# A change to a kernel

A Trainium2 kernel in Tile. Each change is traced through the code before it is run; then its result is given, and at the end why.

## The inputs

From the reference program:

~~~python
D_MODEL = 1024
BATCH = 1
SEQ = 1024
DEPTH = 1
CHUNK = 64
MIX_WIDTH = D_MODEL
CONV_CH = MIX_WIDTH // 2
CONV_WIDTH = 31
CONV_GROUPS = 8
HGRN_WIDTH = MIX_WIDTH - CONV_CH
HGRN_HEADS = 4
HGRN_DK = HGRN_WIDTH // HGRN_HEADS
HGRN_DV = HGRN_WIDTH // HGRN_HEADS
IN_COLS = 2 * CONV_CH + 4 * HGRN_WIDTH
D_FF = 4 * D_MODEL
RMS_EPS = 1e-6
GN_EPS = 1e-5
kernel_name = "hymba_conformer_hgrn2_adaln_block"
_first_inputs = setup_inputs
_narrow_inputs = setup_inputs
~~~

The reference program's inputs, by name, type and shape:

~~~text
x: float32 [1, 1024, 1024]
c: float32 [1, 1024]
w_ada: float32 [1, 1024, 6144]
b_ada: float32 [1, 6144]
lb_logits: float32 [2, 512]
g_pre_mix: float32 [1, 1024]
w_in: float32 [1, 1024, 3072]
b_in: float32 [1, 3072]
w_dw: float32 [1, 31, 512]
b_dw: float32 [1, 512]
gn_gain: float32 [1, 512]
gn_bias: float32 [1, 512]
g_hgrn_out: float32 [1, 512]
w_out: float32 [1, 1024, 1024]
g_post_mix: float32 [1, 1024]
g_pre_ffn: float32 [1, 1024]
w_up: float32 [1, 1024, 4096]
w_down: float32 [1, 4096, 1024]
g_post_ffn: float32 [1, 1024]
~~~

## The kernel

This version passes the check below. Parts that the changes do not touch are left out, as marked.

~~~python
from contextlib import ExitStack
import concourse.bass as bass
import concourse.tile as tile
from concourse import mybir
from concourse._compat import with_exitstack
F32 = mybir.dt.float32
F32R = mybir.dt.float32r
U32 = mybir.dt.uint32
BF16 = mybir.dt.bfloat16
AF = mybir.ActivationFunctionType
ALU = mybir.AluOpType
AX = mybir.AxisListType
P = 128
T = 1024
D = 1024
KT = D // P
NT = T // P
TAPS = 31
PADW = TAPS - 1
FF = 4096
NFF = FF // P
GRP = 2
POOL_TAPS = 8
NSLOT = 53
V_C, V_GPM, V_SHM, V_SCM, V_SHF, V_SCF = 0, 8, 16, 24, 32, 40
V_BIN, V_BDW, V_GNG, V_GNB, V_GHG, V_LB0, V_LB1, V_GPF, V_WDW = 48, 72, 76, 80, 84, 88, 92, 96, 104
V_N = V_WDW + 4 * TAPS
MASKED = (1, 2, 4, 8)
M_N = 128 + 64 * len(MASKED)
FIRST = (12, 8, 16)
NEAR = 1.0
MODS_AT = 4
EARLY, LATE = (0, 4, 1, 5, 2, 6), (3, 7)
ORDER = (4, 0, 13, 9, 17, 5, 1, 20, 14, 10, 18, 6, 2, 21, 15, 11, 19, 7, 3, 22, 23)
class Slots:
    def __init__(self, pool, n):
        self.pool, self.free = pool, list(range(n))
    def new(self, dtype=F32):
        return Slot(self, self.free.pop(0), dtype)
    def pair(self):
        return self.new(F32R), self.new(F32R)
class Slot:
    def __init__(self, owner, i, dtype):
        self.owner, self.i = owner, i
        t = owner.pool.tile([P, 1024], dtype, tag=f"s{i}", name=f"s{i}", bufs=1)
        if dtype == F32:
            self.f = t
        else:
            self.r = t
    def release(self):
        self.owner.free.append(self.i)
class Ring:
    def __init__(self, slots, n, dtype=F32):
        self.items = [slots.new(dtype) for _ in range(n)]
        self.k = self.back = 0
    def free(self):
        return self.k - self.back < len(self.items)
    def next(self):
        assert self.free()
        self.k += 1
        return self.items[(self.k - 1) % len(self.items)]
    def give(self, n=1):
        self.back += n
    def release(self):
        assert self.k == self.back
        for s in self.items:
            s.release()
def free_size(ap):
    n = 1
    for d in ap.shape[1:]:
        n *= d
    return n
class Banks:
    def __init__(self, weave, n):
        self.weave, self.n, self.used = weave, n, []
    def free(self):
        return len(self.used) < self.n or self.used[-self.n][1] <= self.weave.now + 0.2
    def take(self, t):
        self.used = self.used[1 - self.n:] + [[t, 1e9]]
        return t
    def done(self, t, key):
        for u in self.used:
            if u[0] is t:
                u[1] = self.weave.t[key]
class Marks:
    def __init__(self, weave):
        self.weave, self.t = weave, {}
    def put(self, name, key):
        self.t[name] = self.weave.t[key]
    def __call__(self, *names):
        return all(n in self.t and self.t[n] <= self.weave.now for n in names)
class Weave:
    def __init__(self):
        self.t = dict(PE=0.0, V=0.0, A=0.0, G=0.0, S=0.0)
        self.sides = []
    @property
    def now(self):
        return self.t["PE"]
    def spend(self, key, us):
        self.t[key] = max(self.t[key], self.now) + us
    def engine(self, eng, key, fixed, per):
        weave = self
        class Timed:
            def __getattr__(self, name):
                op = getattr(eng, name)
                def call(*a, **k):
                    o = a[0] if a else k["out"]
                    weave.spend(key, fixed + per(name) * free_size(o))
                    return op(*a, **k)
                return call
        return Timed()
    def after(self, key, extra=0.15):
        return max(self.t[key], self.now) + extra
    def idle(self, key, backlog):
        return lambda: self.t[key] - self.now < backlog
    def add(self, stream, rank=1):
        self.sides.append([0.0, rank, stream])
        self.sides.sort(key=lambda s: s[1])
        return stream
    def ready(self, due):
        return due() if callable(due) else due <= self.now
    def poll(self):
        progress = True
        while progress:
            progress = False
            for s in list(self.sides):
                if self.ready(s[0]):
                    progress = True
                    try:
                        s[0] = next(s[2])
                        if s[0] is None:
                            s[0] = self.now
                    except StopIteration:
                        self.sides.remove(s)
                    break
    def wait(self, due):
        self.poll()
        while not self.ready(due):
            times = [s[0] for s in self.sides if not callable(s[0])] + ([] if callable(due) else [due])
            times += [self.now + 0.1] * any(callable(d) for d in [due] + [s[0] for s in self.sides])
            times = [x for x in times if x > self.now]
            assert times and self.now < 1e5
            self.t["PE"] = min(times)
            self.poll()
    def run(self, main):
        for due in main:
            if due is None:
                self.poll()
            else:
                self.wait(due)
@with_exitstack
def block_kernel(ctx: ExitStack, tc: tile.TileContext, x, vecs, masks, rows, wada_t, wada_n,
                 win0, win, wout, wup, wdn, out):
    nc = tc.nc
    wv = Weave()
    V = wv.engine(nc.vector, "V", 0.065, lambda n: 1 / 960)
    A = wv.engine(nc.scalar, "A", 0.22, lambda n: 1 / 1400)
    G = wv.engine(nc.gpsimd, "G", 0.1, lambda n: 1 / 1000 if n == "tensor_scalar" else 1 / 460)
    S = wv.engine(nc.sync, "S", 0.0, lambda n: 1.46 / 1024)
    wv.t["S"] = 2.2
    TE = Tensor(nc.tensor, wv)
    after, idle = wv.after, wv.idle
    const = ctx.enter_context(tc.tile_pool(name="const", bufs=1))
    small = ctx.enter_context(tc.tile_pool(name="small", bufs=2))
    big = ctx.enter_context(tc.tile_pool(name="big", bufs=1))
    psum = ctx.enter_context(tc.tile_pool(name="psum", bufs=1, space=bass.MemoryType.PSUM))
    dram = ctx.enter_context(tc.tile_pool(name="dram", bufs=1, space=bass.MemoryType.DRAM))
    ctx.enter_context(tc.manual_schedule())
    slots = Slots(big, NSLOT)
    new, pair = slots.new, slots.pair
    def tiny(name, cols=1):
        return small.tile([P, 8], F32, tag="tiny", name=name, bufs=16)[:, 0:cols]
    def junkt():
        return small.tile([P, 1024], BF16, name="junk", bufs=1)
    def half512(name):
        return small.tile([P, 512], F32, tag="hf", name=name, bufs=2)
    marks = Marks(wv)
    mm = Banks(wv, 2)
    def ps2(name):
        return mm.take(psum.tile([P, 1024], F32, tag="mm", bufs=2, name=name))
    def ps_acc(name):
        return psum.tile([P, 1024], F32, tag="acc", bufs=1, name=name)
    aux = Banks(wv, 2)
    aux_free = aux.free
    def ps1(name):
        return aux.take(psum.tile([P, 512], F32, tag="aux", bufs=2, name=name))
    done1 = aux.done
    H0, H1 = slice(0, 512), slice(512, 1024)
    HALF = (H0, H1)
    def split(src, hi, lo, eng=V):
        A.activation(hi, src, AF.Copy)
        eng.tensor_tensor(lo, src, hi.bitcast(F32), ALU.subtract)
    vec = const.tile([P, V_N], F32, name="vec")
    S.dma_start(vec, vecs)
    msk = const.tile([P, M_N], F32, name="msk")
    ident = msk[:, 0:P]
    eye_u = ident.bitcast(U32)
    lev_u = {h: msk[:, P + 64 * i:P + 64 * (i + 1)].bitcast(U32) for i, h in enumerate(MASKED)}
    ones = const.tile([P, P], F32, name="ones")
    V.memset(ones, 1.0)
    mhalf = const.tile([P, 8], F32, name="mhalf")
    V.memset(mhalf, -0.5)
    c_act = const.tile([P, 8], F32, name="c_act")
    bsc = const.tile([P, 16], F32, name="bsc")
    lbm = const.tile([P, 4], F32, name="lbm")
    le = const.tile([P, 8], F32, name="le")
    lb = const.tile([P, 4], F32, name="lb")
    omlb = const.tile([P, 4], F32, name="omlb")
    gsm = const.tile([P, 8], F32, name="gsm")
    shm = const.tile([P, 8], F32, name="shm")
    gsf = const.tile([P, 8], F32, name="gsf")
    shf = const.tile([P, 8], F32, name="shf")
    def col(i, n=1):
        return vec[:, i:i + n]
    def bcol(j):
        return col(V_BIN + j)
    def consts_a():
        V.tensor_tensor(lbm, col(V_LB0, 4), col(V_LB1, 4), ALU.max)
        V.tensor_tensor(le[:, 0:4], col(V_LB0, 4), lbm, ALU.subtract)
        V.tensor_tensor(le[:, 4:8], col(V_LB1, 4), lbm, ALU.subtract)
        A.activation(le, le, AF.Exp)
        A.activation(c_act, col(V_C, 8), AF.Sigmoid)
        V.tensor_scalar(bsc[:, 0:8], col(V_SCM, 8), 1.0, None, ALU.add)
        V.tensor_scalar(bsc[:, 8:16], col(V_SCF, 8), 1.0, None, ALU.add)
# ... lines 225 to 228 left out
        V.tensor_scalar(omlb, lb, -1.0, 1.0, ALU.mult, ALU.add)
    def rstd_of(ss, n, scale, eps, name, eng=None):
        r = tiny(name, n)
        (eng or V).tensor_scalar(r, ss, scale, eps, ALU.mult, ALU.add)
        nc.gpsimd.tensor_tensor(r, r, mhalf[:, 0:n], ALU.pow)
        wv.spend("G", 0.3 + 0.17 * n)
        return r
    def sumsq(y, name):
        ss = tiny(name + "ss")
        A.activation(junkt(), y, AF.Square, accum_out=ss)
        return ss
    xn = [None] * NT
    def x_load(n):
        xn[n] = new()
        S.dma_start(xn[n].f, x[n * P:(n + 1) * P, :])
        return wv.t["S"]
    def x_norm(n, t):
        yield t + 2.0
        xt = xn[n].f
        ss = sumsq(xt, "ssx")
        yield after("A")
        r = rstd_of(ss, 1, 1.0 / D, 1e-6, "rx", G)
        if n % 2:
            yield after("G")
            V.tensor_scalar(xt, xt, r, None, ALU.mult)
            yield after("V")
        else:
            G.tensor_scalar(xt, xt, r, 0.0, ALU.mult, ALU.add)
            yield after("G")
        x_ready[0] += 1
# ... lines 259 to 263 left out
    def scratch():
        scratches.append(scratches.pop(0))
        return scratches[-1]
    def mod_put(chunk, jj, pm):
        sl = slice(jj * 4, jj * 4 + 4)
        if chunk:
            V.tensor_tensor(gsm[:, sl], pm[:, 0:4], bsc[:, sl], ALU.add)
            V.tensor_tensor(gsm[:, sl], gsm[:, sl], col(V_GPM + jj * 4, 4), ALU.mult)
        else:
            V.tensor_tensor(shm[:, sl], pm[:, 0:4], col(V_SHM + jj * 4, 4), ALU.add)
        mods[chunk, jj] = True
    def mod_block_v(chunk, jj, ring):
        acc = new()
        a = acc.f[:, H0]
# ... lines 278 to 301 left out
        acc.release()
    def mod_block(chunk, jj, ring):
        loads = []
        for kq in range(4):
# ... lines 306 to 330 left out
    def h_halves(k):
        return [tuple(t.r[:, h] for t in hT[k]) for h in HALF]
    def h_evac(ps, hi, lo, sc, bi):
        full = half512("hfull")
        A.activation(full, ps, AF.Identity, bias=bi, scale=sc)
        A.activation(hi, ps, AF.Identity, bias=bi, scale=sc)
        done1(ps, "A")
        V.tensor_tensor(lo, full, hi.bitcast(F32), ALU.subtract)
# ... lines 339 to 343 left out
    def w0_load(k2):
        w0 = w0ring.next().f[:, 0:6 * P]
        S.dma_start(w0, win0[k2])
        return w0, wv.t["S"]
    def first_w(k2, w0, t):
        yield t + 2.0
        for q in range(2):
            k = 2 * k2 + q
            yield idle("G" if k else "V", 0.8)
            ksl = slice(k * P, (k + 1) * P)
            for i in range(3):
                hi, lo = wfirst[i]
                split(w0[:, (q * 3 + i) * P:(q * 3 + i + 1) * P], hi.r[:, ksl], lo.r[:, ksl], G if k else V)
            marks.put(("w0", k), "G" if k else "V")
        w0ring.give()
    start_order = [(k, half) for half in range(2) for k in range(KT)]
    def first_h():
        for k, half in start_order:
            yield lambda: (1, k // 4) in mods and (0, k // 4) in mods and x_ready[0] >= 4 * half + 4
            yield aux_free
            pt = ps1("pt")
            for q in range(4):
                TE.transpose(pt[:, q * P:(q + 1) * P], xn[half * 4 + q].f[:, k * P:(k + 1) * P], ident)
            yield after("PE", 0.1)
            yield idle("A", 0.3)
            h_evac(pt, *h_halves(k)[half], gsm[:, k:k + 1], shm[:, k:k + 1])
            marks.put(("h", k, half), "V")
    def first_mm():
        for k, half in start_order:
            yield lambda: marks(("h", k, half), ("w0", k))
            for i in range(3):
                mm_k(TE, pfirst[i], [w.r for w in wfirst[i]], h_halves(k), k, KT, halves=(half,))
                yield
    def rest():
        yield lambda: mod_loads[0] == 4
        for k in range(2, 4):
            wv.add(first_w(k, *w0_load(k)), 3)
        for n in range(4, 8):
            wv.add(x_norm(n, x_load(n)), 0)
# ... lines 383 to 401 left out
    wv.run(start())
    wv.wait(lambda: not wv.sides)
    wextra.give(2)
    for r in (ring0, w0ring, wextra):
        r.release()
    for xt in xn:
# ... lines 408 to 410 left out
    class Loads:
        def __init__(self, srcs, ring):
            self.srcs, self.ring = srcs, ring
            self.staged, self.ready, self.k = [], [], 0
        def load(self):
            if self.k < len(self.srcs):
                st = stage.next()
                S.dma_start(st.f, self.srcs[self.k])
                self.staged.append(st)
                self.k += 1
        def split(self):
            if self.staged:
                st = self.staged.pop(0)
                hi, lo = self.ring.next(), self.ring.next()
                split(st.f, hi.r, lo.r)
                stage.give()
                self.ready.append((hi.r, lo.r, wv.t["V"]))
        def has(self, n=1):
            return lambda: len(self.ready) >= n and self.ready[n - 1][2] <= wv.now
        def get(self):
            return self.ready.pop(0)[:2]
        def used(self, n=1):
            self.ring.give(2 * n)
    mix = {}
    def put_mix(kt, half, fn):
        if (kt // 2, half) not in mix:
            mix[kt // 2, half] = pair()
        hi, lo = mix[kt // 2, half]
        sl = HALF[kt % 2]
        full = half512("mfull")
        fn(full)
        split(full, hi.r[:, sl], lo.r[:, sl])
        marks.put(("mix", kt, half), "V")
    def tap(j, s):
        return col(V_WDW + j * TAPS + PADW - s)
    convs = [dict() for _ in range(4)]
    heads = [dict() for _ in range(4)]
    def conv_gate(j, ps):
        u = convs[j]["u"] = new()
        A.activation(u.f, ps, AF.Sigmoid, bias=bcol(4 + j))
        mm.done(ps, "A")
        yield
    def conv_val(j, ps):
        u = convs[j]["u"]
        yield after("A")
        V.scalar_tensor_tensor(u.f, ps, bcol(j), u.f, ALU.add, ALU.mult)
        mm.done(ps, "V")
        yield after("V")
        wv.add(conv_far(j), 8)
        wv.add(conv_near(j), 9)
    def conv_far(j):
        c = convs[j]
        nd = TAPS - POOL_TAPS
        c["pacc"] = new()
        pa, uf = c["pacc"].f, c["u"].f
        prod = new()
        yield idle("G", 0.3)
        G.memset(pa[:, 0:nd], 0.0)
        G.tensor_scalar(pa[:, nd:], uf[:, 0:T - nd], tap(j, nd), 0.0, ALU.mult, ALU.add)
        for s in range(nd + 1, TAPS):
            yield idle("G", 0.3)
            G.tensor_scalar(prod.f[:, 0:T - s], uf[:, 0:T - s], tap(j, s), 0.0, ALU.mult, ALU.add)
            yield idle("G", 0.3)
            G.tensor_tensor(pa[:, s:], pa[:, s:], prod.f[:, 0:T - s], ALU.add)
        prod.release()
        c["far"] = True
    near_turn = [0]
    def conv_near(j):
        c = convs[j]
        uf = c["u"].f
        yield lambda: near_turn[0] == j
        acc = ps_acc("cacc")
        for s in range(0, TAPS - POOL_TAPS):
            yield idle("V", NEAR)
            if s == 0:
                V.tensor_scalar(acc, uf, tap(j, 0), col(V_BDW + j), ALU.mult, ALU.add)
            else:
                V.scalar_tensor_tensor(acc[:, s:], uf[:, 0:T - s], tap(j, s), acc[:, s:], ALU.mult, ALU.add)
        yield lambda: "far" in c
        V.tensor_tensor(c["pacc"].f, acc, c["pacc"].f, ALU.add)
        c["u"].release()
        near_turn[0] += 1
        for half in range(2):
            wv.add(conv_norm(j, half), 3)
    def conv_norm(j, half):
        y = convs[j]["pacc"]
        yield after("V")
        yield aux_free
        pt = ps1("cpt")
        for q in range(4):
            n = half * 4 + q
            TE.transpose(pt[:, q * P:(q + 1) * P], y.f[:, n * P:(n + 1) * P], ident)
        yield after("PE", 0.2)
        pv = pt.rearrange("p (a c) -> p a c", c=64)
        mu = tiny("gmu", 8)
        V.reduce_sum(mu, pv, axis=AX.X)
        V.tensor_scalar(mu, mu, 1.0 / 64, None, ALU.mult)
        scr = new()
        yc, sq = scr.f[:, H0], scr.f[:, H1]
        ycv = yc.rearrange("p (a c) -> p a c", c=64)
        V.tensor_tensor(ycv, pv, mu[:, :, None].broadcast_to([P, 8, 64]), ALU.subtract)
        done1(pt, "V")
        yield after("V")
        A.activation(sq, yc, AF.Square)
        yield after("A")
        var = tiny("gvar", 8)
        V.reduce_sum(var, sq.rearrange("p (a c) -> p a c", c=64), axis=AX.X)
        r = rstd_of(var, 8, 1.0 / 64, 1e-5, "gr")
        yield after("G")
        V.tensor_tensor(ycv, ycv, r[:, :, None].broadcast_to([P, 8, 64]), ALU.mult)
        yield after("V")
        yield aux_free
        pb = ps1("cpb")
        for q in range(4):
            TE.transpose(pb[:, q * P:(q + 1) * P], yc[:, q * P:(q + 1) * P], ident)
        yield after("PE", 0.2)
        z, sz = yc, sq
        A.activation(z, pb, AF.Identity, bias=col(V_GNB + j), scale=col(V_GNG + j))
# ... lines 529 to 539 left out
    def head_f(j, ps):
        hd = heads[j]
        f, K = hd["f"], hd["K"] = new(), new()
        A.activation(f.f, ps, AF.Sigmoid, bias=bcol(12 + j))
        mm.done(ps, "A")
        yield after("A")
        G.tensor_scalar(f.f, f.f, omlb[:, j:j + 1], lb[:, j:j + 1], ALU.mult, ALU.add)
        G.tensor_scalar(K.f, f.f, -1.0, 1.0, ALU.mult, ALU.add)
        hd["fk"] = after("G")
    def head_q(j, ps):
        hd = heads[j]
        q, Q = hd["q"], hd["Q"] = new(), new()
        A.activation(q.f, ps, AF.Sigmoid, bias=bcol(8 + j))
        yield after("A")
        V.scalar_tensor_tensor(q.f, ps, bcol(8 + j), q.f, ALU.add, ALU.mult)
        mm.done(ps, "V")
        yield hd["fk"]
        V.tensor_tensor(Q.f, q.f, hd["f"].f, ALU.mult)
        yield after("V")
        wv.add(head_att(j), 1)
# ... lines 560 to 616 left out
    def to_nat(src, dst):
        for half in range(2):
            yield aux_free
            pt = ps1("tn")
            for i in range(4):
                n = half * 4 + i
                TE.transpose(pt[:, i * P:(i + 1) * P], src[:, n * P:(n + 1) * P], ident)
            yield after("PE", 0.1)
            A.activation(dst[:, HALF[half]], pt, AF.Copy)
            done1(pt, "A")
    def head_v(j, ps):
        vT = new()
        A.activation(vT.f, ps, AF.Identity, bias=bcol(16 + j))
        mm.done(ps, "A")
        yield after("A")
        v = new()
        yield from to_nat(vT.f, v.f)
        vT.release()
        heads[j]["v"] = v
# ... lines 636 to 671 left out
    def head_gate(j, ps):
        sg = new()
        A.activation(sg.f, ps, AF.Sigmoid, bias=bcol(20 + j))
        yield after("A")
        V.scalar_tensor_tensor(sg.f, ps, bcol(20 + j), sg.f, ALU.add, ALU.mult)
        mm.done(ps, "V")
        heads[j]["g"] = sg
    def head_out(j, half):
# ... lines 680 to 682 left out
        po = ps1("po")
        for i in range(4):
            n = half * 4 + i
            sl = slice(n * P, (n + 1) * P)
            osl = po[:, i * P:(i + 1) * P]
            TE.matmul(osl, lhsT=att[:, n, :], rhs=v[:, sl], start=True, stop=(n == 0))
            if n:
                TE.matmul(osl, lhsT=Q[:, sl], rhs=St[:, sl], start=False, stop=True)
        if half:
            att_turn[0] += 1
        yield after("PE", 0.1)
        ov = po.rearrange("p (n c) -> p n c", c=P)
        scr = new()
        sq, on = scr.f[:, H0], scr.f[:, H1]
        A.activation(sq, po, AF.Square)
        yield after("A")
        ss = tiny("oss", 4)
        V.reduce_sum(ss, sq.rearrange("p (n c) -> p n c", c=P), axis=AX.X)
        r = rstd_of(ss, 4, 1.0 / P, 1e-6, "ors")
        yield after("G")
        V.tensor_tensor(on.rearrange("p (n c) -> p n c", c=P), ov,
                        r[:, :, None].broadcast_to([P, 4, P]), ALU.mult)
        done1(po, "V")
        yield after("V")
        yield aux_free
        pt = ps1("pot")
        for i in range(4):
            TE.transpose(pt[:, i * P:(i + 1) * P], on[:, i * P:(i + 1) * P], ident)
        yield after("PE", 0.1)
        put_mix(4 + j, half, lambda o: V.scalar_tensor_tensor(
            o, pt, col(V_GHG + j), sg.f[:, HALF[half]], ALU.mult, ALU.mult))
        done1(pt, "V")
        scr.release()
        if half:
            for s in (hd["v"], hd["Q"], hd["S"], sg):
                s.release()
    AFTER = (conv_val, conv_gate, head_q, head_f, head_v, head_gate)
    def mod_nat(chunk, ring, acc, backlog=1.0):
        for k in range(KT):
            yield ring.free
            wt = ring.next().f
            S.dma_start(wt, wada_n[chunk, k])
            yield wv.t["S"] + 2.0
            yield idle("V", backlog)
            if k == 0:
                V.tensor_scalar(acc.f, wt, c_act[:, 0:1], None, ALU.mult)
            else:
                V.scalar_tensor_tensor(acc.f, wt, c_act[:, k:k + 1], acc.f, ALU.mult, ALU.add)
            ring.give()
        yield after("V")
    grow = [None, None]
    def gate_rows(i, ring):
        acc = new()
        yield from mod_nat((0, 3)[i], ring, acc)
        grow[i] = new()
        g = grow[i].f
        br = ring.next().f
        S.dma_start(br, rows[2 * i:2 * i + 1, :].broadcast_to([P, D]))
        yield wv.t["S"] + 2.0
        for h in HALF:
            yield aux_free
            pg = ps1("pg")
            TE.matmul(pg, lhsT=ones, rhs=acc.f[:, h], start=True, stop=True)
            yield after("PE", 0.1)
            V.tensor_tensor(g[:, h], pg, br[:, h], ALU.add)
            done1(pg, "V")
        ring.give()
        gr = ring.next().f
        S.dma_start(gr, rows[2 * i + 1:2 * i + 2, :].broadcast_to([P, D]))
        yield wv.t["S"] + 2.0
        V.tensor_tensor(g, g, gr, ALU.mult)
        ring.give()
        acc.release()
    fcols = [False, False]
    def ffn_cols(which, ring):
        acc = new()
        yield from mod_nat(2 - which, ring, acc)
        yield aux_free
        pm = ps1("pm")
        for k in range(KT):
            TE.matmul(pm[:, k:k + 1], lhsT=acc.f[:, k * P:(k + 1) * P], rhs=ones[:, 0:1],
                      start=True, stop=True)
        acc.release()
        yield after("PE", 0.1)
        if which == 0:
            V.tensor_tensor(gsf, pm[:, 0:8], bsc[:, 8:16], ALU.add)
            V.tensor_tensor(gsf, gsf, col(V_GPF, 8), ALU.mult)
        else:
            V.tensor_tensor(shf, pm[:, 0:8], col(V_SHF, 8), ALU.add)
        done1(pm, "V")
        fcols[which] = True
    def mods_mid():
        yield from gate_rows(0, sring)
        yield from ffn_cols(0, sring)
        yield from ffn_cols(1, sring)
    wring.give(4)
    for j, ps in zip(FIRST, pfirst):
        wv.add(AFTER[j // 4](j % 4, ps), 0)
    def mixer():
        loads = Loads([win[j] for j in ORDER], wring)
        loads.load()
        loads.load()
        loads.split()
        for i, j in enumerate(ORDER):
            yield loads.has()
            yield mm.free
            w = loads.get()
            ps = ps2(f"pj{j}")
            for k in range(KT):
                if k == 1:
# ... lines 793 to 795 left out
                yield
            loads.used()
            wv.add(AFTER[j // 4](j % 4, ps), 0)
            if i == MODS_AT:
# ... lines 800 to 802 left out
    for hl in hT:
        for t in hl:
            t.release()
    wo = {}
    def load_wo():
        for k in EARLY + LATE:
            yield lambda: len(slots.free) > 6 and stage.free()
            st = stage.next()
            S.dma_start(st.f, wout[k * P:(k + 1) * P, :])
            yield wv.t["S"] + 2.0
            yield idle("V", 1.0)
            hi, lo = pair()
            split(st.f, hi.r, lo.r)
            stage.give()
            wo[k] = (hi, lo)
            marks.put(("wo", k), "V")
    wring.release()
    wv.add(load_wo(), 4)
    x2d = dram.tile([T, D], F32, name="x2d")
    h2 = {}
    def post(y, xt, gate, name):
        ss = sumsq(y, name)
        yield after("A")
        r = rstd_of(ss, 1, 1.0 / D, 1e-6, name + "r", G)
        yield after("G")
        for h in HALF:
            tmp = half512("ptmp")
            V.scalar_tensor_tensor(tmp, y[:, h], r, gate[:, h], ALU.mult, ALU.mult)
            V.tensor_tensor(xt[:, h], xt[:, h], tmp, ALU.add)
        mm.done(y, "V")
    xs = [None] * NT
    part = {}
    def part_evac(n, po):
        part[n] = new()
        A.activation(part[n].f, po, AF.Copy)
        mm.done(po, "A")
        yield
    def out_tile(n, po):
        tsl = slice(n * P, (n + 1) * P)
        xt = new()
        S.dma_start(xt.f, x[tsl, :])
        yield after("PE", 0.1)
        if n in part:
            V.tensor_tensor(part[n].f, po, part[n].f, ALU.add)
            mm.done(po, "V")
            po = part[n].f
            yield after("V")
        yield lambda: grow[0] is not None
        yield from post(po, xt.f, grow[0].f, "p")
        if n in part:
            part[n].release()
        S.dma_start(x2d[tsl, :], xt.f)
        yield after("V")
        ss = sumsq(xt.f, "ssx2")
        yield after("A")
        r = rstd_of(ss, 1, 1.0 / D, 1e-6, "rx2", G)
        G.tensor_scalar(xt.f, xt.f, r, 0.0, ALU.mult, ALU.add)
        yield after("G")
        xs[n] = xt
    def h2_half(half):
        yield lambda: all(xs[half * 4 + q] for q in range(4)) and all(fcols)
        for k in range(KT):
            yield aux_free
            pt = ps1("pt2")
            for q in range(4):
                TE.transpose(pt[:, q * P:(q + 1) * P], xs[half * 4 + q].f[:, k * P:(k + 1) * P], ident)
            if k % 2 == 0:
                h2[k // 2, half] = pair()
            hi, lo = (t.r[:, HALF[k % 2]] for t in h2[k // 2, half])
            yield after("PE", 0.1)
            h_evac(pt, hi, lo, gsf[:, k:k + 1], shf[:, k:k + 1])
            marks.put(("h2", half, k), "V")
        for q in range(4):
            xs[half * 4 + q].release()
    def out_mm(ns, ks, evac):
        pos = {}
        for k in ks:
            for n in ns:
                half, q = n // 4, n % 4
                yield lambda: marks(("mix", k, half), ("wo", k)) and (n in pos or mm.free())
                if n not in pos:
                    pos[n] = ps2("pout")
                po = pos[n]
                sl = slice((k % 2) * 512 + q * P, (k % 2) * 512 + (q + 1) * P)
                mm_step(TE, [po[:, H0], po[:, H1]], [m.r[:, sl] for m in mix[k // 2, half]],
                        [w.r for w in wo[k]], k == ks[0], k == ks[-1])
                if k == ks[-1]:
                    wv.add(evac(n, po), 0)
                yield
    def out_proj():
        for ns in (0, 1), (2,), (3,), (4,), (5,):
            yield from out_mm(ns, EARLY, part_evac)
        for n in range(4):
            yield from out_mm((n,), LATE, out_tile)
        wv.add(h2_half(0), 1)
        for n in (6, 7):
            yield from out_mm((n,), EARLY + LATE, out_tile)
        for k in EARLY:
            for t in wo[k]:
                t.release()
        for key in list(mix):
            if key[0] in (0, 2):
                for t in mix.pop(key):
                    t.release()
        wv.add(ffn_loads(), 5)
        for n in (4, 5):
            yield from out_mm((n,), LATE, out_tile)
        for m in mix.values():
            for t in m:
                t.release()
        wv.add(h2_half(1), 1)
        for k in LATE:
            for t in wo[k]:
                t.release()
    def h2_halves(k):
        return [tuple(t.r[:, HALF[k % 2]] for t in h2[k // 2, half]) if (k // 2, half) in h2 else None
                for half in range(2)]
    NS = 4
    groups = [(j, j + 1) for j in range(0, NFF - 4, 2)] + [tuple(range(NFF - 4, NFF))]
    yacc = [None] * NT
    us = {}
    wfirst2 = []
    def room(n):
        return lambda: len(slots.free) >= n
    def ffn_loads():
        for j in range(NS):
            yield lambda: stage.free() and len(slots.free) >= 6
            st = stage.next()
            S.dma_start(st.f, wup[j])
            yield wv.t["S"] + 2.0
            yield idle("V", 2.0)
            w = pair()
            split(st.f, w[0].r, w[1].r)
            stage.give()
            wfirst2.append(w)
            marks.put(("wup", j), "V")
    def up_evac(j, ps):
        r = rring.next().f
        us[j] = pair()
        hi, lo = (t.r for t in us[j])
        A.activation(r, ps, AF.Relu)
        mm.done(ps, "A")
        A.activation(hi, r, AF.Square)
        yield after("A")
        V.tensor_tensor(r, r, r, ALU.mult)
        V.tensor_tensor(lo, r, hi.bitcast(F32), ALU.subtract)
        rring.give()
        marks.put(("u", j), "V")
    def down_tile(g, n, halves):
        yield after("PE", 0.1)
        first = yacc[n] is None
        if first:
            yacc[n] = new()
        ys = [yacc[n].f[:, h] for h in HALF]
        for y, p in zip(ys, halves):
            if first:
                A.activation(y, p, AF.Copy)
            else:
                V.tensor_tensor(y, p, y, ALU.add)
        if n % 2 == 0:
            for p in halves:
                done1(p, "A" if first else "V")
        if g == len(groups) - 1:
            tsl = slice(n * P, (n + 1) * P)
            xt = new()
            S.dma_start(xt.f, x2d[tsl, :])
            yield after("V")
            yield from post(yacc[n].f, xt.f, grow[1].f, "f")
            S.dma_start(out[tsl, :], xt.f)
            xt.release()
    def evac_half(jj, half, ps):
        yield after("PE", 0.1)
        r = new()
        A.activation(r.f, ps, AF.Relu)
        mm.done(ps, "A")
        for i, j in enumerate(jj):
            if half == 0:
                us[j] = pair()
            A.activation(us[j][0].r[:, HALF[half]], r.f[:, HALF[i]], AF.Square)
        V.tensor_tensor(r.f, r.f, r.f, ALU.mult)
        yield after("A")
        for i, j in enumerate(jj):
            hi, lo = (t.r[:, HALF[half]] for t in us[j])
            V.tensor_tensor(lo, r.f[:, HALF[i]], hi.bitcast(F32), ALU.subtract)
            marks.put(("u", j), "V")
        r.release()
    def ffn_start():
        for half in range(2):
            for j0 in range(0, NS, 2):
                yield mm.free
                ps = ps2("pup")
                for i in range(2):
                    yield lambda: marks(("wup", j0 + i))
                    w = [t.r for t in wfirst2[j0 + i]]
                    for k in range(KT):
                        yield lambda: marks(("h2", half, k))
                        mm_one(TE, ps[:, HALF[i]], w, h2_halves(k)[half], k, KT)
                        yield
                wv.add(evac_half((j0, j0 + 1), half, ps), 0)
    def proj_and_start():
        yield from out_proj()
        yield from ffn_start()
    wv.run(proj_and_start())
    att_s.release()
    grow[0].release()
    sring.release()
    for w in wfirst2:
        for t in w:
            t.release()
    wring = Ring(slots, 4, F32R)
    dring = Ring(slots, 8, F32R)
    rring = Ring(slots, 1)
    ups = Loads([wup[j] for j in range(NS, NFF)], wring)
    downs = Loads([wdn[j * P:(j + 1) * P, :] for j in range(NFF)], dring)
    def up(j):
        yield ups.has()
        yield mm.free
        w = ups.get()
        ps = ps2("pup")
        for k in range(KT):
            mm_k(TE, ps, w, h2_halves(k), k, KT)
            yield
        ups.used()
        wv.add(up_evac(j, ps), 0)
    def down(g):
        js = groups[g]
        yield downs.has(len(js))
        ws = [downs.get() for _ in js]
        for n in range(NT):
            tsl = slice(n * P, (n + 1) * P)
            if n % 2:
                pd = ps_acc("pdn")
                halves = [pd[:, H0], pd[:, H1]]
            else:
                yield lambda: aux.free() and aux.used[-1][1] < wv.now + 0.2
                halves = [ps1("pdn0"), ps1("pdn1")]
            for i, j in enumerate(js):
                yield lambda: marks(("u", j))
                mm_step(TE, halves, [t.r[:, tsl] for t in us[j]], ws[i], i == 0, j == js[-1])
            wv.add(down_tile(g, n, halves), 0)
            yield
            if n in (0, 4):
                ups.load()
            if n in (2, 6):
                ups.split()
        downs.used(len(js))
        for j in js:
            for t in us[j]:
                t.release()
    def ffn():
        for _ in range(2):
            downs.load()
            downs.load()
            downs.split()
            downs.split()
        j = NS
        for g in range(len(groups)):
            if g == 8:
                wv.add(gate_rows(1, Ring(slots, 1)), 10)
            yield from down(g)
            for _ in range(2):
                if j < NFF:
                    downs.load()
                    yield from up(j)
                    downs.split()
                    j += 1
            if j == NFF:
                j += 1
                for hl in h2.values():
                    for t in hl:
                        t.release()
    wv.run(ffn())
    wv.wait(lambda: not wv.sides)
class Tensor:
    def __init__(self, te, weave):
        self.te, self.weave = te, weave
    def matmul(self, out, lhsT, rhs, **k):
        n, m = free_size(rhs), free_size(lhsT)
        if rhs.dtype == F32R:
            self.weave.t["PE"] += max(n, 2 * m) / 2400
        else:
            self.weave.t["PE"] += 4 * max(n, m) / 2400
        return self.te.matmul(out, lhsT=lhsT, rhs=rhs, **k)
    def transpose(self, out, in_, identity):
        self.weave.t["PE"] += 0.107
        return self.te.transpose(out, in_, identity)
def mm_k(TE, ps, w, h, k, nk, halves=(0, 1)):
    wh, wl = w
    ksl = slice(k * P, (k + 1) * P)
    for i in halves:
        TE.matmul(ps[:, i * 512:(i + 1) * 512], lhsT=wh[:, ksl], rhs=h[i][0], start=(k == 0), stop=False)
    for i in halves:
        TE.matmul(ps[:, i * 512:(i + 1) * 512], lhsT=wh[:, ksl], rhs=h[i][1], start=False, stop=False)
    for i in halves:
        TE.matmul(ps[:, i * 512:(i + 1) * 512], lhsT=wl[:, ksl], rhs=h[i][0], start=False,
                  stop=(k == nk - 1))
def mm_one(TE, ps, w, h, k, nk):
    ksl = slice(k * P, (k + 1) * P)
    for i, (a, b) in enumerate(((w[0], h[0]), (w[0], h[1]), (w[1], h[0]))):
        TE.matmul(ps, lhsT=a[:, ksl], rhs=b, start=(k == 0 and i == 0), stop=(k == nk - 1 and i == 2))
def mm_step(TE, halves, stat, mov, first, last):
    (sh, sl), (mh, ml) = stat, mov
    hs = [slice(0, 512), slice(512, 1024)]
    for i in range(2):
        TE.matmul(halves[i], lhsT=sh, rhs=mh[:, hs[i]], start=first, stop=False)
    for i in range(2):
        TE.matmul(halves[i], lhsT=sh, rhs=ml[:, hs[i]], start=False, stop=False)
    for i in range(2):
        TE.matmul(halves[i], lhsT=sl, rhs=mh[:, hs[i]], start=False, stop=last)
def pack_cols(np, a):
    return a.reshape(-1, P).T
def host_arrays(np, i):
    f = lambda n: np.asarray(i[n])
    b_ada, b_in = f("b_ada")[0], f("b_in")[0]
    wd = f("w_dw")[0].T.reshape(4, P, TAPS).transpose(1, 0, 2).reshape(P, 4 * TAPS)
# ... lines 1118 to 1133 left out
    win = wi.transpose(2, 1, 0, 3).reshape(24, P, D)
    win0 = wi[:, :, list(FIRST)].reshape(KT // 2, 2, P, 3 * P).transpose(0, 2, 1, 3).reshape(KT // 2, P, 6 * P)
    wup = f("w_up")[0].reshape(KT, P, NFF, P).transpose(2, 1, 0, 3).reshape(NFF, P, D)
    arrs = dict(x=f("x")[0], vecs=vecs, masks=masks, rows=rows, wada_t=wada_t, wada_n=wada_n,
                win0=win0, win=win, wout=f("w_out")[0], wup=wup, wdn=f("w_down")[0])
    return {k: np.ascontiguousarray(v) for k, v in arrs.items()}
def kernel(**inputs):
    import numpy as np
    import concourse.bacc as bacc
    from concourse.bass_utils import run_bass_kernel_spmd
    arrays = host_arrays(np, inputs)
    nc = bacc.Bacc("TRN2", target_bir_lowering=False, num_devices=1, dynamic_dma_scratch_size=1024)
    args = [nc.dram_tensor("in_" + n, a.shape, mybir.dt.from_np(a.dtype), kind="ExternalInput").ap()
            for n, a in arrays.items()]
    o = nc.dram_tensor("out_y", (T, D), F32, kind="ExternalOutput").ap()
    with tile.TileContext(nc) as tc:
        block_kernel(tc, *args, o)
    r = run_bass_kernel_spmd(nc, [{"in_" + n: a for n, a in arrays.items()}], core_ids=[0])
    return r.results[0]["out_y"].reshape(1, T, D)
~~~

## The check

Each version is built for the chip and then run in the instruction-level simulator with its race detector on. The run must end, and the outputs must be finite and agree with the reference within bounds. A version can fail by a data race, a semaphore race, a deadlock, NaN or inf, wrong values, a read of memory that it has not written, or a refusal by the build. The simulator fills memory that was never written with NaN and refuses most reads of bytes that still belong to an earlier tile. Tile gives a tile its slot at its first write; tiles of one tag take their slots in the order in which the code first writes them, while other ready work may be reordered; a deadlock over slots is found when the kernel is built.

## Change 1, to the kernel above

~~~diff
--- before.py
+++ after.py
@@ -20,18 +20,20 @@
 FF = 4096
 NFF = FF // P
 GRP = 2
-POOL_TAPS = 8
+FINAL = (0, 1, 2, 3, 4, 5, 6, 7)
+ACT_OF, ACT_TAPS = 2, 1
+POOL_TAPS = 11
 NSLOT = 53
 V_C, V_GPM, V_SHM, V_SCM, V_SHF, V_SCF = 0, 8, 16, 24, 32, 40
 V_BIN, V_BDW, V_GNG, V_GNB, V_GHG, V_LB0, V_LB1, V_GPF, V_WDW = 48, 72, 76, 80, 84, 88, 92, 96, 104
 V_N = V_WDW + 4 * TAPS
 MASKED = (1, 2, 4, 8)
 M_N = 128 + 64 * len(MASKED)
-FIRST = (12, 8, 16)
+FIRST = (4, 0, 12)
 NEAR = 1.0
 MODS_AT = 4
 EARLY, LATE = (0, 4, 1, 5, 2, 6), (3, 7)
-ORDER = (4, 0, 13, 9, 17, 5, 1, 20, 14, 10, 18, 6, 2, 21, 15, 11, 19, 7, 3, 22, 23)
+ORDER = (8, 5, 16, 1, 13, 9, 17, 20, 14, 10, 18, 6, 2, 21, 15, 11, 19, 7, 3, 22, 23)
 class Slots:
     def __init__(self, pool, n):
         self.pool, self.free = pool, list(range(n))
@@ -168,6 +170,9 @@
     ctx.enter_context(tc.manual_schedule())
     slots = Slots(big, NSLOT)
     new, pair = slots.new, slots.pair
+    def free(tiles):
+        for t in tiles:
+            t.release()
     def tiny(name, cols=1):
         return small.tile([P, 8], F32, tag="tiny", name=name, bufs=16)[:, 0:cols]
     def junkt():
@@ -468,10 +473,16 @@
         G.memset(pa[:, 0:nd], 0.0)
         G.tensor_scalar(pa[:, nd:], uf[:, 0:T - nd], tap(j, nd), 0.0, ALU.mult, ALU.add)
         for s in range(nd + 1, TAPS):
-            yield idle("G", 0.3)
-            G.tensor_scalar(prod.f[:, 0:T - s], uf[:, 0:T - s], tap(j, s), 0.0, ALU.mult, ALU.add)
-            yield idle("G", 0.3)
-            G.tensor_tensor(pa[:, s:], pa[:, s:], prod.f[:, 0:T - s], ALU.add)
+            for a, b in ((s, 512), (512, T)):
+                p = prod.f[:, a:b]
+                if s % ACT_OF < ACT_TAPS:
+                    yield idle("A", 0.8)
+                    A.activation(p, uf[:, a - s:b - s], AF.Copy, scale=tap(j, s))
+                else:
+                    yield idle("G", 0.3)
+                    G.tensor_scalar(p, uf[:, a - s:b - s], tap(j, s), 0.0, ALU.mult, ALU.add)
+                yield idle("G", 0.3)
+                G.tensor_tensor(pa[:, a:b], pa[:, a:b], p, ALU.add)
         prod.release()
         c["far"] = True
     near_turn = [0]
@@ -731,9 +742,9 @@
             ring.give()
         yield after("V")
     grow = [None, None]
-    def gate_rows(i, ring):
+    def gate_rows(i, ring, backlog=1.0):
         acc = new()
-        yield from mod_nat((0, 3)[i], ring, acc)
+        yield from mod_nat((0, 3)[i], ring, acc, backlog)
         grow[i] = new()
         g = grow[i].f
         br = ring.next().f
@@ -822,14 +833,15 @@
     h2 = {}
     def post(y, xt, gate, name):
         ss = sumsq(y, name)
+        tmps = [half512("ptmp") for _ in HALF]
+        for tmp, h in zip(tmps, HALF):
+            V.tensor_tensor(tmp, y[:, h], gate[:, h], ALU.mult)
+        mm.done(y, "V")
         yield after("A")
         r = rstd_of(ss, 1, 1.0 / D, 1e-6, name + "r", G)
         yield after("G")
-        for h in HALF:
-            tmp = half512("ptmp")
-            V.scalar_tensor_tensor(tmp, y[:, h], r, gate[:, h], ALU.mult, ALU.mult)
-            V.tensor_tensor(xt[:, h], xt[:, h], tmp, ALU.add)
-        mm.done(y, "V")
+        for tmp, h in zip(tmps, HALF):
+            V.scalar_tensor_tensor(xt[:, h], tmp, r, xt[:, h], ALU.mult, ALU.add)
     xs = [None] * NT
     part = {}
     def part_evac(n, po):
@@ -839,6 +851,7 @@
         yield
     def out_tile(n, po):
         tsl = slice(n * P, (n + 1) * P)
+        yield lambda: len(slots.free) > 0
         xt = new()
         S.dma_start(xt.f, x[tsl, :])
         yield after("PE", 0.1)
@@ -892,28 +905,22 @@
     def out_proj():
         for ns in (0, 1), (2,), (3,), (4,), (5,):
             yield from out_mm(ns, EARLY, part_evac)
-        for n in range(4):
-            yield from out_mm((n,), LATE, out_tile)
-        wv.add(h2_half(0), 1)
-        for n in (6, 7):
-            yield from out_mm((n,), EARLY + LATE, out_tile)
-        for k in EARLY:
-            for t in wo[k]:
-                t.release()
-        for key in list(mix):
-            if key[0] in (0, 2):
-                for t in mix.pop(key):
-                    t.release()
-        wv.add(ffn_loads(), 5)
-        for n in (4, 5):
-            yield from out_mm((n,), LATE, out_tile)
-        for m in mix.values():
-            for t in m:
-                t.release()
+        last_full = max(FINAL.index(n) for n in (6, 7))
+        for i, n in enumerate(FINAL):
+            yield from out_mm((n,), LATE if n < 6 else EARLY + LATE, out_tile)
+            if n == 3:
+                for kk in range(4):
+                    free(mix[kk, 0])
+                wv.add(h2_half(0), 1)
+                wv.add(ffn_loads(), 5)
+            if i == last_full:
+                for k in EARLY:
+                    free(wo[k])
+                free(mix[0, 1] + mix[2, 1])
+        for k in LATE:
+            free(wo[k])
+        free(mix[1, 1] + mix[3, 1])
         wv.add(h2_half(1), 1)
-        for k in LATE:
-            for t in wo[k]:
-                t.release()
     def h2_halves(k):
         return [tuple(t.r[:, HALF[k % 2]] for t in h2[k // 2, half]) if (k // 2, half) in h2 else None
                 for half in range(2)]
@@ -943,25 +950,20 @@
         A.activation(r, ps, AF.Relu)
         mm.done(ps, "A")
         A.activation(hi, r, AF.Square)
-        yield after("A")
-        V.tensor_tensor(r, r, r, ALU.mult)
+        A.activation(r, r, AF.Square)
+        yield after("A")
         V.tensor_tensor(lo, r, hi.bitcast(F32), ALU.subtract)
         rring.give()
         marks.put(("u", j), "V")
-    def down_tile(g, n, halves):
+    def down_tile(g, n, pd):
         yield after("PE", 0.1)
         first = yacc[n] is None
         if first:
             yacc[n] = new()
-        ys = [yacc[n].f[:, h] for h in HALF]
-        for y, p in zip(ys, halves):
-            if first:
-                A.activation(y, p, AF.Copy)
-            else:
-                V.tensor_tensor(y, p, y, ALU.add)
-        if n % 2 == 0:
-            for p in halves:
-                done1(p, "A" if first else "V")
+            A.activation(yacc[n].f, pd, AF.Copy)
+        else:
+            V.tensor_tensor(yacc[n].f, pd, yacc[n].f, ALU.add)
+        mm.done(pd, "A" if first else "V")
         if g == len(groups) - 1:
             tsl = slice(n * P, (n + 1) * P)
             xt = new()
@@ -970,6 +972,25 @@
             yield from post(yacc[n].f, xt.f, grow[1].f, "f")
             S.dma_start(out[tsl, :], xt.f)
             xt.release()
+    last_ss = tiny("fss", 2)
+    def down_last(n, pd):
+        tsl = slice(n * P, (n + 1) * P)
+        xt = new()
+        S.dma_start(xt.f, x2d[tsl, :])
+        y, gate = yacc[n].f, grow[1].f
+        tmps = [half512("ptmp") for _ in HALF]
+        for i, h in enumerate(HALF):
+            yield lambda: marks(("last", i))
+            V.tensor_tensor(y[:, h], pd[:, h], y[:, h], ALU.add)
+            A.activation(junkt()[:, h], y[:, h], AF.Square, accum_out=last_ss[:, i:i + 1])
+            V.tensor_tensor(tmps[i], y[:, h], gate[:, h], ALU.mult)
+        yield after("A")
+        G.tensor_tensor(last_ss[:, 0:1], last_ss[:, 0:1], last_ss[:, 1:2], ALU.add)
+        r = rstd_of(last_ss[:, 0:1], 1, 1.0 / D, 1e-6, "fr", G)
+        yield after("G")
+        for tmp, h in zip(tmps, HALF):
+            V.scalar_tensor_tensor(xt.f[:, h], tmp, r, xt.f[:, h], ALU.mult, ALU.add)
+            S.dma_start(out[tsl, h], xt.f[:, h])
     def evac_half(jj, half, ps):
         yield after("PE", 0.1)
         r = new()
@@ -1030,16 +1051,22 @@
         ws = [downs.get() for _ in js]
         for n in range(NT):
             tsl = slice(n * P, (n + 1) * P)
-            if n % 2:
-                pd = ps_acc("pdn")
-                halves = [pd[:, H0], pd[:, H1]]
-            else:
-                yield lambda: aux.free() and aux.used[-1][1] < wv.now + 0.2
-                halves = [ps1("pdn0"), ps1("pdn1")]
+            if n % 2 == 0:
+                yield mm.free
+            pd = ps_acc("pdn") if n % 2 else ps2("pdn")
+            if g == len(groups) - 1 and n == NT - 1:
+                wv.add(down_last(n, pd), 0)
+                for h in range(2):
+                    for i, j in enumerate(js):
+                        mm_half(TE, pd[:, HALF[h]], [t.r[:, tsl] for t in us[j]],
+                                [w[:, HALF[h]] for w in ws[i]], i == 0, j == js[-1])
+                        yield
+                    marks.put(("last", h), "PE")
+                break
             for i, j in enumerate(js):
                 yield lambda: marks(("u", j))
-                mm_step(TE, halves, [t.r[:, tsl] for t in us[j]], ws[i], i == 0, j == js[-1])
-            wv.add(down_tile(g, n, halves), 0)
+                mm_step(TE, [pd[:, H0], pd[:, H1]], [t.r[:, tsl] for t in us[j]], ws[i], i == 0, j == js[-1])
+            wv.add(down_tile(g, n, pd), 0)
             yield
             if n in (0, 4):
                 ups.load()
@@ -1058,7 +1085,7 @@
         j = NS
         for g in range(len(groups)):
             if g == 8:
-                wv.add(gate_rows(1, Ring(slots, 1)), 10)
+                wv.add(gate_rows(1, Ring(slots, 1), 0.1), 10)
             yield from down(g)
             for _ in range(2):
                 if j < NFF:
@@ -1096,6 +1123,11 @@
     for i in halves:
         TE.matmul(ps[:, i * 512:(i + 1) * 512], lhsT=wl[:, ksl], rhs=h[i][0], start=False,
                   stop=(k == nk - 1))
+def mm_half(TE, ps, stat, mov, first, last):
+    (sh, sl), (mh, ml) = stat, mov
+    TE.matmul(ps, lhsT=sh, rhs=mh, start=first, stop=False)
+    TE.matmul(ps, lhsT=sh, rhs=ml, start=False, stop=False)
+    TE.matmul(ps, lhsT=sl, rhs=mh, start=False, stop=last)
 def mm_one(TE, ps, w, h, k, nk):
     ksl = slice(k * P, (k + 1) * P)
     for i, (a, b) in enumerate(((w[0], h[0]), (w[0], h[1]), (w[1], h[0]))):
~~~

### Trace

1. The hunks, in order.
 - Constants: `POOL_TAPS = 11`, new `FIRST` and `ORDER`, and `FINAL`, `ACT_OF`, `ACT_TAPS`.
 - `free(tiles)` helper.
 - `conv_far`: products in two column halves, even taps on ScalarE, into `prod` and `pa`.
 - `gate_rows`: a backlog argument.
 - `post`: two tiles of tag `hf` (bufs=2) written before two yields and read after them.
 - `out_tile`: a wait for one free slot.
 - `out_proj`: new order and new release points for `mix` and `wo`.
 - `up_evac`: the square moves to ScalarE.
 - `down_tile` and `down`: tags `mm` and `acc` instead of `aux` and `acc`.
 - `down_last`, `last_ss`, `mm_half`: the last output tile in two column halves, with two `hf` tiles.

2. `conv_far`. nd = 31-11 = 20, so near taps are 0..19 and far taps 20..30. The memset covers `pa[:, 0:20]` and tap 20 writes `pa[:, 20:]`. For s=21 the halves are (21,512) and (512,1024), reading `uf[:, 0:491]` and `uf[:, 491:1003]`. For s=25 the second half reads 487:999; for s=30 it reads 482:994. Every `p` read was written just before over the same a:b. All operands are in SBUF, which suits both GpSimd and ScalarE. The Trainium skill gives an ACTIVATE a scale that may be a per-partition pointer. Columns and writers close this one.

3. `FIRST = (4, 0, 12)` maps through `AFTER[j // 4]` to `conv_gate(0)`, `conv_val(0)`, `head_f(0)`. Is `convs[0]["u"]` set before `conv_val` reads it? Streams of equal rank keep insertion order under a stable sort, and `conv_gate` emits before its first yield, so yes. In `ORDER`, 5 precedes 1, 13 precedes 9, and 8 follows the first-round 12, so `hd["fk"]` exists. FIRST plus ORDER cover 24 projections without repeats. The bank of `pfirst` is set in omitted lines.

4. `out_proj`. At n=3 every half-0 matmul has been emitted, and tiles 4..7 read only `mix[.., 1]`; releasing `mix[kk, 0]` is in order. `last_full` is 7, after the last EARLY use. LATE weights and `mix[1,1]`, `mix[3,1]` go after the loop. No later emitted read touches them. A complete slot count cannot be formed from the printed lines.

5. `up_evac`: `hi` takes Square of `r`, then `r` is squared in place on the same engine, then VectorE subtracts. The data dependency is tracked on `r`. `mm_half` starts with `i == 0` and stops with `j == js[-1]`, on columns of separate banks for h=0 and h=1, so accumulation bits are not shared. `last_ss` columns 0 and 1 are both written by `accum_out` before GpSimd adds them.

6. `post`. Quoted: `tmps = [half512("ptmp") for _ in HALF]`, then `V.tensor_tensor(tmp, y[:, h], gate[:, h], ALU.mult)`, then `yield after("A")`, `yield after("G")`, then `V.scalar_tensor_tensor(xt[:, h], tmp, r, ...)`. Both `hf` slots are occupied across two yields. Formerly a tile was written and read with no yield between. Can another stream write an `hf` tile inside that window? Candidates include `h_evac` in `h2_half(0)`, a neighbouring `post`, and `down_last`.

7. The last group gives a case with numbers. js has 4 entries; each `mm_half` costs 3·512/2400 = 0.64 µs in the weave. Let time 0 be the end of n=6's matmuls. `down_tile(6)` yields until 0.1. Polls come after each `mm_half` of n=7.
 - Poll 0.64: `down_tile(6)` emits the add; V becomes 0.64 + 0.065 + 1024/960 = 1.77, due 1.92.
 - Due is 1.9217, while the third poll stands at 1.92, so it resumes at 2.56.
 - Poll 2.56: `sumsq` puts A at 2.56 + 0.95 = 3.51; both tmps are written; due 3.66.
 - `marks.put(("last", 0), "PE")` follows at 2.56.
 - Poll 3.2: tile 6 is not due. `down_last` finds ("last", 0) and emits `V.tensor_tensor(tmps[0], ...)`, the third `hf` tile, before tile 6's `scalar_tensor_tensor`.
 Existing V or A backlog only moves tile 6 later.

8. What does that third write need? Both `hf` slots belong to tile 6's tmps. Their release follows their last reader, `scalar_tensor_tensor` on VectorE, which is emitted later in the code. The waiting write is also a VectorE instruction. The Trainium skill states that VectorE is strict FIFO, so with the emitted order kept, the write stands ahead of the instruction that would free its slot.

9. Could reordering save it? Tile 6's `scalar_tensor_tensor` depends only on its tmp, on `r` from GpSimd and on `xt`, not on the blocked write. A scheduler that moved ready work past the blocked write would resolve it. The kernel enters `tc.manual_schedule()`, and its `Banks` assign 1e9 until the evacuation has been emitted, which keeps a PSUM slot's reuse behind its last reader in code order. `near_turn` does the same for `acc`. That points to code order being kept, though it does not prove it.

10. The same hazard occurs earlier. `h2_half(0)` starts after tile 3 while tiles 4..7 go through `post`. Its `h_evac` writes `hfull` on ScalarE and at once emits the VectorE subtract that needs it; inside a post window the subtract stands ahead of the freeing instruction. A post window spans about 0.95 µs on ScalarE plus about 0.6 µs on GpSimd, and `h2_half` polls throughout.

11. `down` otherwise: `ps2` is taken after `mm.free` for even n, `acc` for odd n, and tile 5's evacuation is emitted about 5 µs before n=7. The `break` still reaches `downs.used` and the releases.

12. Weighing. The columns, writers, banks and releases close. The one open fault is the two-slot `hf` tag held over yields, with the interleaving at poll 3.2 following from the printed cost model. The forecast is a slot deadlock found at build time, with doubt remaining over whether the scheduler keeps code order.

Verdict before the run: it deadlocks (chance of passing: 35 in 100).

### Result

The version deadlocked.

~~~text
DeadlockException: Deadlock detected!
Tile ptmp_3677 (needed by I-3679, InstTensorTensor from kernel.py::111) is waiting for a slot of tag 'hf' of pool 'small' (bufs=2); all of that tag's slots are held by ptmp_3661, ptmp_3662.
Tile pout_3720 (needed by I-3721, InstMatmult from kernel.py::1112) is waiting for a slot of tag 'mm' of pool 'psum' (bufs=2); all of that tag's slots are held by pout_3651, pout_3684.
If the tiles on a line above must be live at the same time, raise bufs= for their tag or give some of them another tag.
  line 1181, in kernel: with tile.TileContext(nc) as tc:
~~~

## Trying a fix

Step 6 found this with "a neighbouring `post`", and step 8 its mechanism: VectorE's `ptmp_3677` write, I-3679, precedes the readers freeing `ptmp_3661` and `ptmp_3662`. `pout_3720` likely only follows, with both `mm` banks waiting on VectorE. The product needs storage outside `hf`; `y` itself already has it.

~~~diff
--- before.py
+++ after.py
@@ -834,13 +834,12 @@
     def post(y, xt, gate, name):
         ss = sumsq(y, name)
-        tmps = [half512("ptmp") for _ in HALF]
-        for tmp, h in zip(tmps, HALF):
-            V.tensor_tensor(tmp, y[:, h], gate[:, h], ALU.mult)
+        yield after("A")
+        r = rstd_of(ss, 1, 1.0 / D, 1e-6, name + "r", G)
+        for h in HALF:
+            V.tensor_tensor(y[:, h], y[:, h], gate[:, h], ALU.mult)
+        yield after("G")
+        for h in HALF:
+            V.scalar_tensor_tensor(xt[:, h], y[:, h], r, xt[:, h], ALU.mult, ALU.add)
         mm.done(y, "V")
-        yield after("A")
-        r = rstd_of(ss, 1, 1.0 / D, 1e-6, name + "r", G)
-        yield after("G")
-        for tmp, h in zip(tmps, HALF):
-            V.scalar_tensor_tensor(xt[:, h], tmp, r, xt[:, h], ALU.mult, ALU.add)
     xs = [None] * NT
     part = {}
~~~

`post` now holds no `hf` tile, and `h_evac` and `put_mix` use theirs without a yield. `down_last` keeps two, but nothing else writes `hf` then. The square is emitted before `y` is overwritten, and no caller needs the old `y`. Tiles 6 and 7 keep their `mm` bank until the final read, guarded by `Banks`. No space is added. Shifted emission times may bring a slot shortage, and a hidden fault elsewhere remains possible. Chance of passing: 82 in 100.

The patched version passed the check.

The run confirms that `post` without `hf` tiles lets the build finish and the outputs agree; the patched version was not run on a chip. It does not show `mm` was only a consequence. The patch cures the fault. It gives up the multiply before the first yield, now behind the square, and the early `mm.done` for tiles 6 and 7. `down_last` still holds two `hf` tiles over yields.

## Why change 1 failed

The rule comes from the message and the check's text. A tile takes its slot at its first write, so a third tile of a two-slot tag waits until an earlier one has been read or written for the last time; that last read or write must not in turn wait for the third tile's write, whether by standing behind it on one queue whose code order is kept, as here under `tc.manual_schedule()`, or through other queues. In the original kernel `half512("ptmp")` came after both yields, each tile being read by the next VectorE instruction.

On a chip. The build stops while the instructions are being ordered, so no program exists and nothing reaches a chip.

The trace in hindsight. The forecast was right. Step 6 decided it: it saw both `hf` slots held over two yields and listed "a neighbouring `post`" among the writers; step 8 gave the queue order that makes it fatal. The case worked in step 7, `down_tile(6)` against `down_last`, recounts correctly (0.64, 1.77, 1.92, 2.56, 3.51), but the build stopped earlier, among `out_tile` streams, so neither that case nor step 10's `h2_half(0)` case is the one reported. Step 11's "about 5 µs" is too long: n=6's matmuls take 5.12 µs in the weave, but tile 5's evacuation is emitted at the first poll after 0.1, at 1.28, so about 3.8 µs before n=7; nothing depends on it. The result settles step 9's doubt: no reordering freed the slots. The patched version still holds two `hf` tiles over yields in `down_last`, but tile 6's `post` no longer takes any.

To carry over. When a change moves the first write of tiles of a small tag ahead of a yield and their last read behind it, count how many interleaved streams can be inside that gap, and check whether the next stream's write is queued ahead of the read that frees the slot.
